# A change to a kernel

A Trainium2 kernel in raw Bass. Each change is traced through the code before it is run; then its result is given, and at the end why.

## The inputs

From the reference program:

~~~python
D_MODEL = 1024
BATCH = 1
SEQ = 256
DEPTH = 1
GRID_W = 64
CTX_LEN = 256
DN_HEADS = 8
DN_HEAD_DIM = 128
DN_WIDTH = DN_HEADS * DN_HEAD_DIM
SHORT_CONV = 5
CHUNK = 64
POOL_GROUPS = 4
POOL_WINDOWS = (2, 4, 8, 16)
POOL_WIDTH = D_MODEL
POOL_GROUP_DIM = POOL_WIDTH // POOL_GROUPS
D_MIX = DN_WIDTH + POOL_WIDTH
PROJ_SIZES = (3 * DN_WIDTH, 4 * DN_HEADS, DN_WIDTH, POOL_WIDTH, POOL_WIDTH)
D_PROJ = sum(PROJ_SIZES)
PROJ_SPLITS = tuple(int(s) for s in np.cumsum(PROJ_SIZES)[:-1])
EPS = 1e-6
DEPTH_2 = 2
N_MIXERS = 2
N_A = (DEPTH_2 + 1) // 2
N_B = DEPTH_2 // 2
N_MOD = 9
D_FF = 2816
CONV_DIM = D_MODEL
CONV_W = 3
MLA_HEADS = 8
QK_NOPE = 128
QK_ROPE = 64
QK_HEAD = QK_NOPE + QK_ROPE
V_HEAD = 128
Q_LORA = 256
KV_LORA = 128
ROPE_BASE = 10000.0
QK_SCALE = QK_HEAD ** -0.5
Q_BLOCK = 128
_drawn_inputs = setup_inputs
def setup_inputs(seed=0):
    out = dict(first_inputs(seed))
    for name, value in second_inputs(seed + 1).items():
        if name != "x":
            out[name + "_2"] = value
    return out
def setup_inputs(seed=0):
    import zlib
    import numpy as np
    out = dict(_drawn_inputs(seed))
    spreads = {}
    factors = {'b_mod': 4.547,
     'ctx_2': 4.112,
     'mla_g_qa_2': 8.0,
     'mla_g_kva_2': 6.451,
     'mla_g_q_2': 8.0,
     'mla_g_k_2': 8.0}
    for name, (base, spread) in spreads.items():
        noise = np.random.default_rng([zlib.crc32(name.encode()), seed]).standard_normal(out[name].shape)
        drawn = base * np.exp(spread * noise) if base else spread * noise
        out[name] = __import__('jax').numpy.asarray(drawn.astype(out[name].dtype))
    for name, factor in factors.items():
        out[name] = (out[name] * factor).astype(out[name].dtype)
    return out
~~~

## The kernel

This version passes the check below. Parts that the changes do not touch are left out, as marked.

~~~python
from contextlib import ExitStack
import numpy as np
import concourse.bass as bass
from concourse import mybir
F32 = mybir.dt.float32
F32R = mybir.dt.float32r
ACT = mybir.ActivationFunctionType
ALU = mybir.AluOpType
AX_X = mybir.AxisListType.X
P = 128
D = 1024
KT = D // P
L = 256
T = 2 * L
# ... lines 15 to 17 left out
HALF = FT // 2
EPS = 1e-6
CONV = 5
# ... lines 21 to 23 left out
NOPE, ROPE = 128, 64
QK_HEAD = NOPE + ROPE
TILES_PER_CHUNK = 8
CHUNK = TILES_PER_CHUNK * P
RING = 3
BANKS = 6
MOD_BANK, MISC_BANK = 6, 7
CH_IN = 0
N_IN = 51
CH_OUT = CH_IN + N_IN
N_OUT = 16
N_FFN = 2 * (2 * HALF + HALF * KT // TILES_PER_CHUNK)
CH_FFN = [CH_OUT + N_OUT, 0, 0, 0]
CH_SC = CH_FFN[0] + N_FFN
N_SC = 32
CH_FFN[1] = CH_SC + N_SC
CH_FFN[2] = CH_FFN[1] + N_FFN
CH_MLA = CH_FFN[2] + N_FFN
N_MLA = 17
CH_FFN[3] = CH_MLA + N_MLA
N_CHUNKS = CH_FFN[3] + N_FFN
AHEAD = 2
N_STREAM = N_CHUNKS + AHEAD + 1
OUT_ORDER = list(range(8, 16)) + list(range(8))
MOD_COLS = 2048
MOD_GROUPS = 11
MOD_TILES = MOD_COLS // P
# ... lines 51 to 65 stand in the diff
    NORM_GAIN = 0
    FINAL_GAIN = 8
    G_NORM = 16
    POOL_SCALE = 64
    DN_GAIN = 72
    CONV = 73
# ... lines 72 to 79 left out
    SEL = 226 + MOD_GROUPS * MOD_TILES + 24
    N = SEL + 7 + 32
# ... lines 82 to 106 left out
def mark_plan():
    stages = {}
    before = [0] * (N_CHUNKS + 1)
    groups_before = {}
    count = groups = 0
    def stage(name, first_chunk, sizes):
# ... lines 113 to 116 left out
        for n in sizes:
# ... lines 118 to 125 left out
            turn = n if isinstance(n, Together) else Together(1, n)
# ... lines 127 to 145 left out
        for half in range(2):
            stage(("ffn", n, half), CH_FFN[n] + half * N_FFN // 2,
                  [Together(FFN_FIRST, 8)] + [8] * (2 * HALF - FFN_FIRST) + [HALF] * KT)
    before[N_CHUNKS] = count
    return before, stages, groups_before
CHUNK_BEFORE, GROUP_DONE, GROUPS_BEFORE = mark_plan()
def two_block_kernel(nc, stream, modstream, tokens, ctx2, conds, cols_in, consts_in, rope_tab, count_in, out):
    ctx = ExitStack()
    def sem(name):
        return ctx.enter_context(nc.semaphore(name))
# ... lines 156 to 184 left out
    for d in (FWD, BWD):
        for room, names in (("inner", ("ac", "atc")), ("outer", ("xc", "xtc"))):
            for at, name in enumerate(names):
                W[d][name] = W[d][room][:, 2 * at:2 * at + 2, :].rearrange("p a b -> p (a b)")\
# ... lines 189 to 194 left out
    with Scope() as s:
# ... lines 196 to 199 left out
        qT = s("qT", [P, HEADS, L])
        v_tok = s("v_tok", [P, 4, HEADS, P])
        z_dn = s("z_dn", [P, HEADS, L])
        y_pool = s("y_pool", [P, KT, L])
        mod_raw = s("mod_raw", [P, 3, CHUNK])
        mod_row = s("mod_row", [P, 512])
# ... lines 206 to 211 stand in the diff
        gb_tok = s("gb_tok", [P, 4, 64])
        cum = s("cum", [P, 4, 16])
        e_cum = s("e_cum", [P, 4, 16])
        be_cum = s("be_cum", [P, 4, 16])
# ... lines 216 to 273 left out
    bank = [ctx.enter_context(nc.psum_tensor(f"bank{b}", [P, 512], F32)) for b in range(8)]
    raw_full = [sem(f"raw_full{i}") for i in range(RING)]
    mod_full = [sem(f"mod_full{i}") for i in range(2 * MOD_BLOCKS)]
    first_sq = [sem(f"first_sq{i}") for i in range(2)]
    recur_full = [sem(f"recur_full{i}") for i in range(RECUR_RING)]
    late_full = [sem(f"late_full{i}") for i in range(LATE_RING)]
# ... lines 280 to 288 left out
    linear_done = sem("linear_done")
    groups_read = sem("groups_read")
    cond_ready = sem("cond_ready")
    mod_used = sem("mod_used")
# ... lines 293 to 298 stand in the diff
    rstd_ready = sem("rstd_ready")
    rstd_spread = sem("rstd_spread")
    scaled = sem("scaled")
    norm_hi = sem("norm_hi")
# ... lines 303 to 307 left out
    dve_count = [0]
    dve_loop = [0]
    def C(i, rows=P):
        return consts[0:rows, i, :]
    def col(i, n=1):
        return cols[:, i:i + n]
# ... lines 314 to 324 left out
    def step(ins):
        dve_count[0] += 1
        ins.then_inc(dve_step, 1)
        nc.vector.wait_ge(dve_step, dve_loop[0] + dve_count[0])
    def load_chunk(sp, i, slot):
        sp.dma_start(w_raw[:, slot, :], stream[i]).then_inc(raw_full[slot], 16)
    def mod_where(p):
        g, q = p // MOD_PARTS, p % MOD_PARTS
        return (g, q // 2, q % 2) if g < MOD_GROUPS - 1 else (g, q, 0)
    def mod_buffer(p):
        if p < MOD_LATE:
            n, slot = divmod(p - MOD_EARLY, RECUR_RING)
            room = mod_raw[:, slot, :] if slot < 3 else w_raw[:, slot - 3, :]
            return room, recur_full[slot], 16 * (n + 1)
        n, slot = divmod(p - MOD_LATE, LATE_RING)
        return late[:, slot, :], late_full[slot], 16 * (n + 1)
    def load_mod(sp, p):
        g, k, half = mod_where(p)
        room, full, _ = mod_buffer(p)
        sp.dma_start(room, modstream[g * MOD_PARTS + 2 * k + half]).then_inc(full, 16)
    def load_block(sp, b, kh):
        for half_ in range(2):
            first = 2 * (KT // 2 * kh) + half_
# ... lines 348 to 353 stand in the diff
        load_mod(sp, MOD_LATE + q)
    def stream_loads(sp, first, last):
        while first < last and first % RING:
            sp.wait_ge(w_lo_ready, first - RING + 1)
            load_chunk(sp, first, first % RING)
            first += 1
        rounds = (last - first) // RING
        if rounds > 0:
            with sp.Fori(0, rounds) as r:
                for s_ in range(RING):
                    sp.wait_ge(w_lo_ready, r * RING + (first + s_ - RING + 1))
                    load_chunk(sp, r * RING + (first + s_), s_)
            first += rounds * RING
        while first < last:
            sp.wait_ge(w_lo_ready, first - RING + 1)
            load_chunk(sp, first, first % RING)
            first += 1
    IN_LOADS = N_IN + AHEAD + 1
    def sp_program(sp):
        sp.dma_start(cond[:], conds[:]).then_inc(cond_in, 16)
# ... lines 374 to 386 left out
        stream_loads(sp, RING, IN_LOADS)
        sp.wait_ge(normed, KT)
        sp.dma_start(h[:, :, L:T], ctx2[:]).then_inc(ctx2_in, 16)
        sp.wait_ge(mod_used, MOD_EARLY)
        for r in range(MOD_LATE - MOD_EARLY):
            if r == 3:
                sp.wait_ge(w_lo_ready, IN_LOADS)
            if r >= RECUR_RING:
                sp.wait_ge(mod_used, MOD_EARLY + r - RECUR_RING + 1)
            load_mod(sp, MOD_EARLY + r)
        sp.wait_ge(mod_used, MOD_LATE)
# ... lines 398 to 437 stand in the diff
        nc.gpsimd.tensor_tensor(w_lo[:, slot, :], w_raw[:, slot, :], w_hi[:, slot, :].bitcast(F32),
                                ALU.subtract).then_inc(w_lo_ready, 1)
    def low_halves(pool, first, last):
        with pool.Fori(0, (last - first) // RING) as r:
            for s_ in range(RING):
                low_half(pool, r * RING + (first + s_), s_)
    def pool_program(pool):
        before_recur = N_IN + AHEAD + 1
        assert before_recur % RING == 0
        low_halves(pool, 0, N_IN)
        low_half(pool, N_IN, N_IN % RING)
# ... lines 449 to 451 left out
        for i in range(N_STREAM - N_STREAM % RING, N_STREAM):
            low_half(pool, i, i % RING)
    def product3(pe, out_ap, tile, hi, lo, start, stop, before_low=None):
        slot, j = tile // TILES_PER_CHUNK % RING, tile % TILES_PER_CHUNK
# ... lines 456 to 458 left out
        if before_low is not None:
            before_low()
        return nc.tensor.matmul(out_ap, wh, lo, start=False, stop=stop)
    def linear(pe, key, sizes, first_chunk, rhs, width, group0=0, chunk_off=0, group_off=0,
               before=None, after=None):
        tile = first_chunk * TILES_PER_CHUNK
        first = group0
        for n in sizes:
            turn = n if isinstance(n, Together) else Together(1, n)
            for k in range(turn.k):
                for e in range(first, first + turn.groups):
# ... lines 470 to 480 left out
                    if tile % TILES_PER_CHUNK == 0 or k == turn.k - 1:
                        last.then_inc(linear_done, 1)
            first += turn.groups
            if after is not None:
                for e in range(first - turn.groups, first):
                    after(e)
    def mod_part(pe, p):
        g, k, half = mod_where(p)
        room, full, count = mod_buffer(p)
        pe.wait_ge(full, count)
        if p % MOD_PARTS == 0 and g:
            pe.wait_ge(mod_copied, MOD_BLOCKS + g - 1)
        for jj in range(2):
            j = 2 * half + jj
            which = 0 if g * MOD_COLS + j * 512 < 3 * D else 1
            last = nc.tensor.matmul(bank[MOD_BANK][32 * j:32 * j + 32, :], cond[:, which, k, :],
                                    room[:, jj * 512:(jj + 1) * 512],
                                    start=(k == 0), stop=(k == KT - 1))
        last.then_inc(mod_used, 1)
    def mod_turn(pe, g, b=MISC_BANK):
        pe.wait_ge(mod_copied, MOD_BLOCKS + g)
        pe.wait_ge(mod_ready, MOD_BLOCKS + g - 1)
        for t in range(4):
# ... lines 504 to 516 stand in the diff
        dve.wait_ge(mod_turned, MOD_BLOCKS + g)
        turned = bank[b][:].rearrange("p (b j c) -> p j b c", b=4, j=4)[:, :, :, 0:2]
        t0 = g * MOD_TILES
        bias = col(Cols.BIAS + t0, MOD_TILES).rearrange("p (j b) -> p j b", j=4)
        for c in range(2):
            ins = nc.vector.tensor_tensor(
                mods[:, t0:t0 + MOD_TILES, c].rearrange("p (j b) -> p j b", j=4),
                turned[:, :, :, c], bias, ALU.add)
            if c:
                ins.then_inc(mod_ready, 1)
    NORMS = [(Cols.NORM_GAIN, M_SHIFT, M_SCALE)]
# ... lines 528 to 532 left out
    def dve_gain(dve, i):
        gain, _, scale = NORMS[i]
        for c in range(2):
            last = nc.vector.scalar_tensor_tensor(gains[:, i, :, c], mods[:, scale:scale + KT, c], 1.0,
                                                  col(gain, KT), ALU.add, ALU.mult)
        return last
    def keep_busy(n, b):
        for _ in range(n):
# ... lines 541 to 574 left out
    def dve_norm(dve, i, m, width, before=None):
# ... lines 576 to 578 left out
        def low(k):
            dve.wait_ge(norm_hi, KT * i + k + 1)
            shift = NORMS[i][1]
            for c, s_ in sides(width):
                last = nc.vector.scalar_tensor_tensor(n_lo[:, k, s_], nt[:, k % 2, s_],
                                                      mods[:, shift + k, c:c + 1],
                                                      n_hi[:, k, s_].bitcast(F32), ALU.add, ALU.subtract)
            last.then_inc(normed, 1)
        for k in range(KT):
            if before is not None:
                before(k)
# ... lines 590 to 596 left out
            if k:
                low(k - 1)
        low(KT - 1)
    def turn_bank(key):
        return (GROUPS_BEFORE[key] + 5) % BANKS
    def dve_gate(dve, i):
# ... lines 603 to 621 stand in the diff
            act_rstd(act, m, width)
        if copied is not None:
            act_mod_copy(act, copied)
        shift = NORMS[i][1]
        for k in range(KT):
            act.wait_ge(scaled, KT * i + k + 1)
            for c, s_ in sides(width):
                last = nc.scalar.activation(n_hi[:, k, s_], nt[:, k % 2, s_], ACT.Identity,
                                            bias=mods[:, shift + k, c:c + 1])
            last.then_inc(norm_hi, 1)
    def dve_square(dve, k, s_):
# ... lines 633 to 640 left out
        ins = nc.vector.tensor_tensor(sq_acc[:, s_], sq_acc[:, s_], nt[:, k % 2, s_], ALU.add)
        if k == KT - 2:
            ins.then_inc(sq_ready, 1)
        else:
            step(ins)
    SQUARE_STEPS = 2 * (KT - 2)
    SQ_ROUND = {}
    def split_ahead(act, i, chunk_off=0, mark_off=0, turn_off=0):
        c = i + AHEAD
        act.wait_ge(raw_full[c % RING], 16 * (c // RING + 1) + turn_off)
        if i >= 1:
            act.wait_ge(linear_done, CHUNK_BEFORE[i] + mark_off)
        nc.scalar.copy(w_hi[:, c % RING, :], w_raw[:, c % RING, :]).then_inc(w_hi_ready, 1)
    def block_bank(b):
        return (MOD_BANK, 4)[b]
    def mod_block(pe, b, kh):
        pe.wait_ge(mod_full[2 * b + kh], 32)
        for k in range(KT // 2 * kh, KT // 2 * (kh + 1)):
            for q in range(4):
                half_, sub = divmod(q, 2)
# ... lines 661 to 663 left out
        last.then_inc(mod_used, MOD_PARTS // (2 * MOD_BLOCKS))
    def turn_block(pe, b):
        pe.wait_ge(mod_copied, b + 1)
# ... lines 667 to 687 left out
    def act_start(act):
        act.wait_ge(cond_in, 16)
        nc.scalar.activation(cond[:], cond[:], ACT.Silu).then_inc(cond_ready, 1)
# ... lines 691 to 695 left out
        for b in range(MOD_BLOCKS):
            act.wait_ge(mod_used, MOD_PARTS // MOD_BLOCKS * (b + 1))
            nc.scalar.copy(mod_row[:, b * L:(b + 1) * L], bank[block_bank(b)][:, 0:L]).then_inc(mod_copied, 1)
# ... lines 699 to 711 left out
    def dve_start(dve):
# ... lines 713 to 720 left out
        def low(k):
            dve.wait_ge(norm_hi, k + 1)
            for c, s_ in sides(T):
                last = nc.vector.scalar_tensor_tensor(n_lo[:, k, s_], nt[:, k % 2, s_], mods[:, shift + k, c:c + 1],
                                                      n_hi[:, k, s_].bitcast(F32), ALU.add, ALU.subtract)
            last.then_inc(normed, 1)
        def by_half(ap, b):
            return ap.rearrange("p (h t) -> p h t", h=2)[:, :, 4 * b:4 * b + 4].rearrange("p h (s t) -> p h s t", s=2)
        for b in range(MOD_BLOCKS):
            dve.wait_ge(mod_turned, b + 1)
            turned = bank[block_bank(b)][:, L:T].rearrange("p (t h s x) -> p h s t x", t=2, h=2, s=2)
            for c in range(2):
                ins = nc.vector.tensor_tensor(by_half(mods[:, 0:MOD_TILES, c], b), turned[:, :, :, :, c],
                                              by_half(col(Cols.BIAS, MOD_TILES), b), ALU.add)
            ins.then_inc(mod_ready, 1)
            dve.wait_ge(mod_ready, b + 1)
            for c in range(2):
                ins = nc.vector.scalar_tensor_tensor(gains[:, 0, 4 * b:4 * b + 4, c],
# ... lines 739 to 810 left out
        rows, first = (rk, 4 * hd) if kind == "k" else (rq, 2 * hd)
# ... lines 812 to 824 left out
    def pe_in(pe):
        operands = pe_operands(pe, 0)
        def before(g, k):
# ... lines 828 to 831 left out
            if (g, k) == (4, 0):
                pe.wait_ge(mod_ready, MOD_BLOCKS)
# ... lines 834 to 856 left out
        def after(g):
# ... lines 858 to 864 left out
        def full(g, k):
# ... lines 866 to 876 left out
        for n, (kind, e) in enumerate(IN_TAIL):
            if kind == "pool":
                linear(pe, "in", [2] * 4, CH_IN + TAIL + n, pooled, L, group0=group_of["pool", 4 * e],
                       before=wait_pooled, after=after_pool if e else None)
            else:
                linear(pe, "in", [8], CH_IN + TAIL + n, x_only, L, group0=group_of[kind, e],
                       after=after if n < 3 else None)
# ... lines 884 to 892 left out
    def act_in(act):
# ... lines 894 to 927 left out
        for i, groups in enumerate(IN_CHUNK_GROUPS):
            if i >= 2:
                split_ahead(act, i)
            for g in groups:
# ... lines 932 to 936 left out
                elif g <= 24:
# ... lines 938 to 941 left out
                    nc.scalar.activation(conv[:, ci % 2, 0:w], src[:, 0:w], ACT.Identity,
                                         scale=col(Cols.CONV + ci * CONV + CONV // 2)).then_inc(tap_done, 1)
# ... lines 944 to 974 left out
    def dve_in(dve):
# ... lines 976 to 986 left out
        for ci in range(24):
# ... lines 988 to 991 left out
            for j in (0, 1, 3, 4):
                by = j - CONV // 2
                to = slice(max(0, -by), L - max(0, by))
                of = slice(to.start + by, to.stop + by)
                ins = nc.vector.scalar_tensor_tensor(acc[:, :, to], src[:, :, of], col(Cols.CONV + ci * CONV + j),
# ... lines 997 to 999 left out
            ins.then_inc(groups_read, 1)
# ... lines 1001 to 1068 left out
        def pooled_difference(ui):
# ... lines 1070 to 1094 left out
            for r, (first, last) in enumerate(spans):
                ins = stt(r_[:, r], box_rows[:, r], 1.0 / (last - first), u[:, r], ALU.mult, ALU.subtract)
                if r < ROWS - 1:
                    step(ins)
            ins.then_inc(groups_read, 1)
# ... lines 1100 to 1127 left out
    g_cb, g_gram, g_kt, g_qk, g_at, g_p1, g_p2, g_p3, g_ks, g_vn, g_o, g_st = (
        sem(f"g_{n}") for n in ("cb", "gram", "kt", "qk", "at", "p1", "p2", "p3", "ks", "vn", "o", "st"))
    a_dec, a_qd, a_kt, a_at, a_t1, a_vn = (sem(f"a_{n}") for n in ("dec", "qd", "kt", "at", "t1", "vn"))
    d_gm, d_a, d_atc, d_at, d_pt, d_xm, d_xt, d_half, d_xf, d_rhs, d_vdec, d_state, d_o = (
        sem(f"d_{n}") for n in ("gm", "a", "atc", "at", "pt", "xm", "xt", "half", "xf", "rhs", "vdec", "state", "o"))
    p_mask, p_rhs, p_pt, p_qd, p_at = (sem(f"p_{n}") for n in ("mask", "rhs", "pt", "qd", "at"))
# ... lines 1134 to 1136 left out
    MOD_SLOTS = {"first": 2, "half": 3, "last": 3, "key": 4}
    mod_copies, mod_turns = {}, {}
    m = MOD_EARLY
    for r_ in range(len(ROUNDS)):
        for slot, n_parts in MOD_SLOTS.items():
            for m in range(m, m + n_parts):
                if m % MOD_PARTS == 2 and m >= 2 * MOD_PARTS:
                    mod_turns[r_, slot] = m // MOD_PARTS - 1
                if m % MOD_PARTS == MOD_PARTS - 1:
# ... lines 1146 to 1152 stand in the diff
        step_, hg = ROUNDS[r]
        return [(2 * r + d, d, TILE_ORDER[d][step_], slice(4 * hg, 4 * hg + 4), 3 * (1 - d),
                 slice(8 * d + 4 * hg, 8 * d + 4 * hg + 4)) for d in (FWD, BWD)]
    def tok(t):
        return slice(t * P, (t + 1) * P)
# ... lines 1158 to 1165 left out
    def packed(b, rows=slice(0, P), width=PAIR, at=0):
        return bank[b][rows, at:at + 4 * width].rearrange("p (j c) -> p j c", j=4)
    def upper(b, rows=slice(0, P), width=PAIR):
        return packed(b, rows, width, at=L)
# ... lines 1170 to 1206 left out
    def pe_recur(pe):
        parts = [MOD_EARLY]
# ... lines 1209 to 1330 left out
                        last = nc.tensor.matmul(upper(b0 + 1, blk(dst), BLK)[:, j], w["at"][blk(src), j, blk(dst)],
                                                w["xc"][blk(src), j, in_half(src)], start=True, stop=True)
# ... lines 1333 to 1355 left out
                    last = nc.tensor.matmul(upper(b0 + 1, hi)[:, j], w["at"][lo, j, hi], w["xc"][lo, j],
                                            start=True, stop=True)
# ... lines 1358 to 1393 left out
    def act_recur(act):
# ... lines 1395 to 1423 left out
        for r, (step_, hg) in enumerate(ROUNDS):
# ... lines 1425 to 1437 left out
            for n, d, t, hs, b0, gc in batches:
                act.wait_ge(g_at, n + 1)
                nc.scalar.copy(W[d]["at"][:], b4(b0)).then_inc(a_at, 1)
# ... lines 1441 to 1532 left out
    def dve_recur(dve):
# ... lines 1534 to 1541 left out
        def first_blocks(r, side):
# ... lines 1543 to 1551 left out
            tt(w["xc"], w["xc"], packed_ident.unsqueeze(1).to_broadcast([P, 4, PAIR]), ALU.add).then_inc(d_xm, 1)
# ... lines 1553 to 1562 left out
        def add_level(r, li, side):
# ... lines 1564 to 1566 left out
            tt(w["xc"], w["xc"], packed(b0 + 1), ALU.add).then_inc(d_xm, 1)
            dve.wait_ge(d_xm, nth(5, r, li, d))
            nc.vector.transpose(flat(w["xtc"]), flat(w["xc"])).then_inc(d_xt, 1)
        def outputs(r):
            step_ = ROUNDS[r][0]
            for n, d, t, hs, b0, gc in per_batch(r):
# ... lines 1573 to 1576 left out
                else:
                    dve.wait_ge(d_o, m - 3)
                    tt(o_sum[:, hs, tok(t)], o_sum[:, hs, tok(t)], b4(b0 + 2), ALU.add).then_inc(d_o, 1)
# ... lines 1580 to 1601 left out
        for r, (step_, hg) in enumerate(ROUNDS):
# ... lines 1603 to 1610 left out
            turned_groups(r, "first")
# ... lines 1612 to 1647 left out
            turned_groups(r, "half")
# ... lines 1649 to 1656 left out
            turned_groups(r, "last")
# ... lines 1658 to 1670 left out
            turned_groups(r, "key")
        outputs(len(ROUNDS) - 1)
        dve_mod_bias(dve, RECUR_LAST)
        dve.wait_ge(mod_ready, MOD_BLOCKS + RECUR_LAST)
    o_sq, o_summed, o_ms, o_rs, o_n, y_hi_ready, y_lo_ready = (
        sem(n) for n in ("o_sq", "o_summed", "o_ms", "o_rs", "o_n", "y_hi_ready", "y_lo_ready"))
# ... lines 1677 to 1684 left out
    FINAL_BANK = (GROUPS_BEFORE["ffn", 0, 0] + 5) % BANKS
# ... lines 1686 to 1688 left out
    def pe_out(pe):
        def before(g, k):
            if g == 0 and k % 2 == 0:
                pe.wait_ge(y_lo_ready, k // 2 + 1)
            if g == 7 and k % 4 == 0:
                square_sums(k // 4)
            if g:
# ... lines 1696 to 1702 stand in the diff
                    if i >= 2:
                        pe.wait_ge(o_n, i - 1)
                    for row in range(4 * i, 4 * i + 4):
                        last = nc.tensor.matmul(bank[(MOD_BANK, MISC_BANK)[i % 2]][:, row % 4 * P:(row % 4 + 1) * P],
                                                C(Const.IDENT, 2 * HEADS)[:, row:row + 1].to_broadcast([2 * HEADS, P]),
                                                o_rows, start=True, stop=True)
                    last.then_inc(o_bc, 1)
        def square_sums(k):
            pe.wait_ge(x_squared, k + 1)
            for t in (0, 1):
                nc.tensor.matmul(bank[MISC_BANK][32:34, 0:P], col(Cols.SEL + 7 - t, 2), x_sq[k][:, tok(t)],
                                 start=(k == t == 0), stop=(k == KT - 1 and t == 1))
                last = nc.tensor.matmul(bank[MISC_BANK][0:4, 0:P], col(Cols.SEL + 7 - t, 4), gained_sq[k][:, tok(t)],
                                        start=(k == t == 0), stop=False)
            return last
        for hd in range(HEADS):
            pe.wait_ge(o_sq, hd // 2 + 1)
            for t in (0, 1):
                row = 2 * hd + t
                last = nc.tensor.matmul(bank[MISC_BANK][0:2 * HEADS, 0:P], col(Cols.SEL + 7 - row, 2 * HEADS),
                                        o_squares[:, hd, tok(t)], start=(row == 0), stop=(row == 2 * HEADS - 1))
        last.then_inc(o_summed, 1)
# ... lines 1725 to 1731 stand in the diff
        pe.wait_ge(sq_ready, 2)
        for t in (2, 3):
            nc.tensor.matmul(bank[MISC_BANK][0:4, 0:P], col(Cols.SEL + 7 - t, 4), sq_acc[:, tok(t)],
                             start=False, stop=False)
# ... lines 1736 to 1744 stand in the diff
        for i in range(4):
            nc.gpsimd.tensor_tensor(y_pair(z_dn, i), y_pair(z_dn, i), o_pairs[i], ALU.mult).then_inc(o_gated, 1)
    SQUARES_AFTER = {13: (0, 1), 14: (2, 3, 4), 15: (5,), 16: (6, 7)}
    def act_out_stage(act):
        act.wait_ge(d_o, 8)
# ... lines 1750 to 1753 left out
        split_ahead(act, CH_OUT + 1)
        split_ahead(act, CH_OUT + 2)
        for i in range(4):
            split_ahead(act, CH_OUT + i + 3)
            act.wait_ge(o_n, i + 1)
            nc.scalar.copy(y_pair(y_hi, 4 + i), o_pairs[i]).then_inc(y_hi_ready, 1)
        for i in range(7, N_OUT + 1):
            split_ahead(act, CH_OUT + i)
            for k in SQUARES_AFTER.get(i, ()):
                act.wait_ge(groups_read, GROUPS_BEFORE["out"] + k + 1)
                nc.scalar.activation(x_sq[k], h[:, k, 0:L], ACT.Square)
                nc.scalar.activation(gained_sq[k], h[:, k, 0:L], ACT.Square, scale=col(Cols.FINAL_GAIN + k))\
# ... lines 1766 to 1769 left out
    def dve_out(dve):
        dve.wait_ge(d_o, 8)
        def pool_low(i):
            dve.wait_ge(y_hi_ready, i + 1)
            nc.vector.tensor_tensor(y_pair(y_lo, i), y_pair(y_pool, i), y_pair(y_hi, i).bitcast(F32),
                                    ALU.subtract).then_inc(y_lo_ready, 1)
# ... lines 1776 to 1784 left out
        def out_low(i):
            dve.wait_ge(y_hi_ready, 5 + i)
            nc.vector.tensor_tensor(y_pair(y_lo, 4 + i), o_pairs[i], y_pair(y_hi, 4 + i).bitcast(F32),
                                    ALU.subtract).then_inc(y_lo_ready, 1)
        for i in range(4):
            dve.wait_ge(o_gated, i + 1)
            dve.wait_ge(o_bc, i + 1)
            nc.vector.scalar_tensor_tensor(o_pairs[i], y_pair(z_dn, i), col(Cols.DN_GAIN),
                                           bank[(MOD_BANK, MISC_BANK)[i % 2]][:], ALU.mult, ALU.mult).then_inc(o_n, 1)
# ... lines 1794 to 1803 left out
        for kt in range(KT):
            g = GROUPS_BEFORE["out"] + kt
            dve.wait_ge(linear_done, GROUP_DONE["out"][kt])
            nc.vector.scalar_tensor_tensor(h[:, kt, 0:L], bank[g % BANKS][:, 0:L], mods[:, M_GATE + kt, 0:1],
                                           h[:, kt, 0:L], ALU.mult, ALU.add).then_inc(groups_read, 1)
# ... lines 1809 to 1811 left out
        step(nc.vector.tensor_scalar(norm_rows(L), bank[MISC_BANK][32:34, 0:P], 1.0 / D, EPS, ALU.mult, ALU.add))
# ... lines 1813 to 1815 left out
        step(nc.vector.tensor_scalar(norm_rows(T, 2), norm_rows(T, 2), 1.0 / D, EPS, ALU.mult, ALU.add))
# ... lines 1817 to 1820 left out
    MLA = (5, 6, 4, 0)
    MARKS = GROUP_DONE[("ffn", 0, 1)][-1] - GROUP_DONE[("ffn", 0, 0)][-1]
    HALF_CHUNKS, HALF_GROUPS = N_FFN // 2, 2 * HALF + KT
    def ffn_width(n):
        return T if n < 3 else L
    def pe_operands(pe, i):
        def before(g, k):
            if g:
                return None
            pe.wait_ge(norm_hi, KT * i + k + 1)
            return lambda: pe.wait_ge(normed, KT * i + k + 1)
        return before
    def pe_ffn(pe, n):
# ... lines 1834 to 1840 stand in the diff
                pe.wait_ge(mod_ready, MOD_BLOCKS + turned)
            if n == 0 and g == 5 and k == 0:
                pe.wait_ge(normed, KT * (i + 1))
            return operands(g, k)
        with pe.Fori(0, 2) as half:
            linear(pe, key, [Together(FFN_FIRST, KT)] + [KT] * (2 * HALF - FFN_FIRST), first,
                   lambda g, k: (n_hi[:, k, 0:w], n_lo[:, k, 0:w]), w,
                   chunk_off=half * HALF_CHUNKS, group_off=half * HALF_GROUPS, before=before_up)
            def before(g, k):
                if g == 2 * HALF:
                    pe.wait_ge(hid_lo, half * HALF + (hid0 + k + 1))
            linear(pe, key, [HALF] * KT, first + 2 * HALF, lambda g, k: (g_hi[:, k, 0:w], g_lo[:, k, 0:w]), w,
                   group0=2 * HALF, chunk_off=half * HALF_CHUNKS, group_off=half * HALF_GROUPS, before=before)
    def finished(chunk, together):
        return [] if chunk < together - 1 else list(range(together)) if chunk == together - 1 else [chunk]
    def act_ffn(act, n):
# ... lines 1857 to 1865 stand in the diff
                nc.scalar.copy(g_hi[:, f, 0:w], prod[:, f % 2, 0:w]).then_inc(hid_hi, 1)
            for j in range(HALF_CHUNKS):
                for g in finished(j, FFN_FIRST):
                    f = g // 2
                    if g >= 2 * HALF or g % 2:
                        continue
                    act.wait_ge(linear_done, half * MARKS + GROUP_DONE[key][g])
# ... lines 1873 to 1878 left out
                split_ahead(act, CH_FFN[n] + j + 1, mark_off=half * MARKS,
                            turn_off=half * (16 * HALF_CHUNKS // RING))
                if j == 2 * HALF - 1:
                    high(HALF - 1)
    def dve_residual(dve, key, g_first, gate, w, d, mark_off=0, group_off=0, squares=True):
        g = GROUPS_BEFORE[key] + g_first + d
        dve.wait_ge(linear_done, mark_off + GROUP_DONE[key][g_first + d])
        for c, s_ in sides(w):
            last = nc.vector.scalar_tensor_tensor(h[:, d, s_], bank[g % BANKS][:, s_], gates[:, gate, d, c:c + 1],
                                                  h[:, d, s_], ALU.mult, ALU.add)
        last.then_inc(groups_read, 1)
        if squares:
            dve.wait_ge(groups_read, group_off + (g + 1))
            dve_square(dve, d, slice(0, w))
    def dve_ffn(dve, n):
        i, m, gate, hid0 = FFNS[n]
        w, key = ffn_width(n), ("ffn", n, 0)
        g0 = GROUPS_BEFORE[key]
        def final_norm(k):
            step(nc.vector.scalar_tensor_tensor(h[:, k, 0:L], h[:, k, 0:L], col(Cols.FINAL_GAIN + k),
                                                bank[FINAL_BANK][:, 0:L], ALU.mult, ALU.mult))
        dve_norm(dve, i, m, w, before=None if n else final_norm)
        if n == 1:
            dve_mod_bias(dve, 8, turn_bank(key))
            dve.wait_ge(mod_ready, MOD_BLOCKS + 8)
            step(dve_gate(dve, 4))
            step(dve_gain(dve, 5))
        if n == 2:
            dve_mod_bias(dve, 9, turn_bank(key))
# ... lines 1908 to 1918 stand in the diff
            for f in range(HALF):
                g = g0 + 2 * f + 1
                dve.wait_ge(gate_ready, half * HALF + (hid0 + f + 1))
                dve.wait_ge(linear_done, half * MARKS + GROUP_DONE[key][2 * f + 1])
                if f >= 2:
                    dve.wait_ge(hid_lo, half * HALF + (hid0 + f - 1))
                nc.vector.tensor_tensor(prod[:, f % 2, 0:w], silu[:, f % 2, 0:w], bank[g % BANKS][:, 0:w],
# ... lines 1926 to 1937 stand in the diff
        operands = pe_operands(pe, i)
        def before_in(g, k):
            if g == 5 and k == 0:
                pe.wait_ge(mod_ready, MOD_BLOCKS + RECUR_LAST + 1)
            return operands(g, k)
        linear(pe, "sc", [Together(SC_FIRST, KT)] + [KT] * (24 - SC_FIRST), CH_SC,
               lambda g, k: (n_hi[:, k, :], n_lo[:, k, :]), T,
               before=before_in)
        def before(g, k):
            if g == 24:
                pe.wait_ge(hid_lo, hid0 + k + 1)
        linear(pe, "sc", [KT] * KT, CH_SC + 24, lambda g, k: (g_hi[:, k, :], g_lo[:, k, :]), T, group0=24,
               before=before)
# ... lines 1951 to 1957 stand in the diff
        for j in range(N_SC):
            for g in finished(j, SC_FIRST):
                ct = g // 3
                if g >= 24 or g % 3:
                    continue
                act.wait_ge(linear_done, GROUP_DONE["sc"][g])
                if ct >= 2:
                    act.wait_ge(groups_read, g0 + 3 * ct - 4)
                nc.scalar.copy(silu[:, ct % 2, :], bank[(g0 + g) % BANKS][:]).then_inc(gate_ready, 1)
                if ct:
                    high(ct - 1)
            split_ahead(act, CH_SC + j + 1)
            if j == 23:
                high(KT - 1)
    def dve_sc(dve):
        i, m, gate, hid0 = SC
        g0 = GROUPS_BEFORE["sc"]
        dve_norm(dve, i, m, T)
        dve_mod_bias(dve, RECUR_LAST + 1, turn_bank("sc"))
        dve.wait_ge(mod_ready, MOD_BLOCKS + RECUR_LAST + 1)
# ... lines 1978 to 1980 left out
        def low(ct):
            dve.wait_ge(hid_hi, hid0 + ct + 1)
            nc.vector.tensor_tensor(g_lo[:, ct, :], prod[:, ct % 2, :], g_hi[:, ct, :].bitcast(F32),
                                    ALU.subtract).then_inc(hid_lo, 1)
        for ct in range(KT):
            dve.wait_ge(gate_ready, hid0 + ct + 1)
            dve.wait_ge(linear_done, GROUP_DONE["sc"][3 * ct + 1])
            nc.vector.tensor_tensor(sc_pad[:, ct % 2, :, 1:1 + L],
                                    silu[:, ct % 2, :].rearrange("p (a t) -> p a t", a=2),
                                    bank[(g0 + 3 * ct + 1) % BANKS][:].rearrange("p (a t) -> p a t", a=2),
                                    ALU.mult).then_inc(groups_read, 2)
            dve.wait_ge(groups_read, g0 + 3 * ct + 2)
            for tap in range(3):
                src, wt = sc_pad[:, ct % 2, :, tap:tap + L], col(Cols.SC_CONV + 3 * ct + tap)
                if tap == 0:
                    step(nc.vector.tensor_scalar(conv_view, src, wt, None, ALU.mult))
                else:
                    step(nc.vector.scalar_tensor_tensor(conv_view, src, wt, conv_view, ALU.mult, ALU.add))
            dve.wait_ge(linear_done, GROUP_DONE["sc"][3 * ct + 2])
            if ct >= 2:
                dve.wait_ge(hid_lo, hid0 + ct - 1)
            nc.vector.tensor_tensor(prod[:, ct % 2, :], sc_conv[:], bank[(g0 + 3 * ct + 2) % BANKS][:],
# ... lines 2003 to 2008 stand in the diff
    l_sq, l_summed, l_ms, l_rs, l_scaled, l_hi, l_lo = (
        sem(f"lora_{n}") for n in ("sq", "summed", "ms", "rs", "scaled", "hi", "lo"))
    h_sq, h_summed, h_ms, h_rs, h_scaled, h_turned, h_bc, h_copied = (
        sem(f"head_{n}") for n in ("sq", "summed", "ms", "rs", "scaled", "turned", "bc", "copied"))
    rope_t, rope_turned, rope_done = (sem(f"rope_{n}") for n in ("t", "turned", "done"))
    s_ready, s_taken, s_max, s_exp, s_norm, s_turned, s_copied, s_out, s_out_hi, s_out_lo = (
        sem(f"att_{n}") for n in ("scores", "taken", "max", "exp", "norm", "turned", "copied", "out", "out_hi", "out_lo"))
# ... lines 2016 to 2022 left out
    def tab(at, n=L):
        return rope[:, at:at + n]
    def mla_done(g):
        return GROUP_DONE["mla"][g]
    def pe_mla(pe):
        i, m, _, _ = MLA
        g0 = GROUPS_BEFORE["mla"]
        pe_norm(pe, "mla", m, T, ("mla", 0))
        def latent_width(g):
            return L if g < 2 else T
        linear(pe, "mla", [Together(MLA_FIRST, KT)], CH_MLA,
               lambda g, k: (n_hi[:, k, 0:latent_width(g)], n_lo[:, k, 0:latent_width(g)]), latent_width,
               before=pe_operands(pe, i))
# ... lines 2036 to 2043 left out
        def wait_lora(g, k):
            if g == UQ + 1 and k == 0:
                pe.wait_ge(mod_ready, MOD_BLOCKS + 10)
# ... lines 2047 to 2065 left out
        linear(pe, "mla", [2] * 12, CH_MLA + 4, lambda g, k: (c_hi[:, k, 0:L], c_lo[:, k, 0:L]), L, group0=UQ,
               before=wait_lora)
# ... lines 2068 to 2072 left out
        linear(pe, "mla", [1] * 8, CH_MLA + 7, lambda g, k: (c_hi[:, 2, :], c_lo[:, 2, :]), T, group0=UK,
               before=wait_kv)
        pe.wait_ge(h_sq, 5)
        for j in range(4):
            for x in range(4):
                qt, e = divmod(x, 2)
                half_ = slice(e * ROPE, (e + 1) * ROPE)
# ... lines 2080 to 2119 left out
        nc.tensor.transpose(bank[MOD_BANK][:, 0:P], rq_rows, C(Const.IDENT)).then_inc(h_turned, 1)
# ... lines 2121 to 2134 left out
        def scores(p):
            for qt in range(2):
# ... lines 2137 to 2141 left out
                for e in range(2):
                    half_ = slice(e * ROPE, (e + 1) * ROPE)
# ... lines 2144 to 2185 left out
        linear(pe, "mla", [KT] * KT, CH_MLA + 9, lambda g, k: (n_hi[:, k, 0:L], n_lo[:, k, 0:L]), L, group0=WO,
               before=wait_out)
    def act_mla(act):
        i, m, _, _ = MLA
# ... lines 2190 to 2221 left out
        turned = bank[MOD_BANK][:, 0:P].rearrange("p (x j) -> p j x", x=4)[:, 0:4, :]
        nc.scalar.activation(q_unit[:].rearrange("p (j x) -> p j x", x=4), turned, ACT.Sqrt).then_inc(h_rs, 1)
# ... lines 2224 to 2232 left out
        def softmax(p):
            for x in range(4):
                act.wait_ge(s_max, 2 * p + x // 2 + 1)
                room = prob_rooms[p % 2][:, x, :]
# ... lines 2237 to 2260 left out
    def dve_mla(dve):
        i, m, gate, _ = MLA
# ... lines 2263 to 2265 left out
        dve.wait_ge(mod_ready, MOD_BLOCKS + 10)
# ... lines 2267 to 2292 left out
        nc.vector.tensor_scalar(kr[:], kr[:], col(Cols.G_K + 1), None, ALU.mult).then_inc(rope_t, 1)
# ... lines 2294 to 2308 left out
        nc.vector.tensor_scalar(q_raw, q_raw, col(Cols.G_Q + 1), None, ALU.mult).then_inc(rope_t, 1)
        nc.vector.tensor_scalar(q_nope, q_nope, qk_gain[:], None, ALU.mult).then_inc(h_scaled, 1)
        dve.wait_ge(h_summed, 5)
        nc.vector.tensor_scalar(rq_rows, bank[MOD_BANK][:, 0:P], QK_HEAD * EPS, None, ALU.add).then_inc(h_ms, 1)
        for p in range(2):
            part = q_raw[:, 2 * p:2 * p + 2, :]
            turned = probs[:, p, :].rearrange("p (a t) -> p a t", a=2)
# ... lines 2316 to 2320 left out
            nc.vector.tensor_tensor(part, part, turned, ALU.add).then_inc(h_scaled, 1)
# ... lines 2322 to 2332 left out
        def find_max(p):
            room = prob_rooms[p % 2]
            for qt in range(2):
                for e in range(2):
# ... lines 2337 to 2342 left out
                    nc.vector.tensor_tensor(room[:, x, :], bank[x][:], k_unit[:, hd, :], ALU.mult).then_inc(s_taken, 1)
# ... lines 2344 to 2349 left out
        def normalise(p):
            for qt in range(2):
# ... lines 2352 to 2354 left out
                for e in range(2):
                    x = 2 * qt + e
                    room = prob_rooms[p % 2][:, x, :]
                    nc.vector.tensor_scalar(room, room, ssum[:, p % 2, x:x + 1], None, ALU.mult).then_inc(s_norm, 1)
# ... lines 2359 to 2372 left out
    def store(sp):
        for d in range(KT):
            sp.wait_ge(groups_read, GROUPS_BEFORE[("ffn", 3, 1)] + 2 * HALF + d + 1)
# ... lines 2376 to 2379 left out
    def _(sp):
# ... lines 2381 to 2383 left out
    def _(pool):
        pool_program(pool)
    @block.tensor
    def _(pe):
# ... lines 2388 to 2398 left out
    def _(act):
# ... lines 2400 to 2410 left out
    def _(dve):
# ... lines 2412 to 2430 left out
def lay_out(i):
# ... lines 2432 to 2439 left out
    first = np.concatenate([_tiles(ab), _tiles(wk)])
# ... lines 2441 to 2443 left out
    def ffn(layer, n):
        t1, t3 = _tiles(i["ffn_w1_2"][layer, n]), _tiles(i["ffn_w3_2"][layer, n])
        t2 = _tiles(i["ffn_w2_2"][layer, n])
        for half in range(2):
# ... lines 2448 to 2492 left out
    for at, g in ((Cols.G_Q, i["mla_g_q_2"][0]), (Cols.G_K, i["mla_g_k_2"][0])):
# ... lines 2494 to 2538 left out
~~~

## The check

Each version is built for the chip and then run in the instruction-level simulator with its race detector on. The run must end, and the outputs must be finite and agree with the reference within bounds. A version can fail by a data race, a semaphore race, a deadlock, NaN or inf, wrong values, a read of memory that it has not written, or a refusal by the build. The simulator fills memory that was never written with NaN and refuses most reads of bytes that still belong to an earlier tile. The race detector takes semaphore waits and drains, with what follows from them, as order. Queue order serves between TensorE's matmuls and transposes, except in the row-tile case below; on another engine it does not order a compute instruction's write after an earlier compute instruction's read, whatever the distance. It also counts as data races, when nothing orders them, two engines on one PSUM bank and 32-partition quadrant, reads included; two matmuls from different row tiles of one tiling mode into one bank and quadrant; and two Pool instructions in which different Q7 cores both read or both write the same 16 partitions, the cores being counted from each operand's start partition. A wait on an engine's compute instruction covers its earlier compute instructions. Most reads of SBUF or PSUM bytes last written under another tensor's name are refused, padding included.

## Change 1, to the kernel above

~~~diff
--- before.py
+++ after.py
@@ -51,15 +51,13 @@
 MOD_PARTS = 2 * KT
 M_SHIFT, M_SCALE, M_GATE = 0, 8, 16
 MOD_ROUND = 12
-RECUR_RING, LATE_RING = 6, 9
+RECUR_RING, LATE_RING = 6, 4
 MOD_EARLY = MOD_PARTS
 MOD_BLOCKS = 2
 MOD_LATE = MOD_EARLY + 8 * MOD_ROUND
 MOD_END = MOD_PARTS * (MOD_GROUPS - 1) + MOD_PARTS // 2
-LATE_OUT = {10: 1, 11: 1, 12: 1, 13: 1}
-LATE_END = (3, 4, 3)
-LATE_TURNS = {("ffn", 0): (0, 0, 2, None), ("sc", 0): (4, 4, 3, 7), ("ffn", 1): (5, 0, 7, 8), ("ffn", 2): (5, 4, 0, 9), ("mla", 0): (4, 4, 0, 10)}
-IDLE = {("ffn", 2): (0, 0, 1), ("mla", 0): (0, 0, 1), ("ffn", 3): (4, 1, 1)}
+LATE_TURNS = {("sc", 0): 7, ("ffn", 1): 8, ("ffn", 2): 9, ("mla", 0): 10}
+IDLE = {("ffn", 0): (0, 0, 2), ("sc", 0): (1, 2, 1), ("ffn", 1): (1, 2, 1), ("ffn", 2): (1, 1, 1), ("mla", 0): (1, 1, 1), ("ffn", 3): (4, 1, 1)}
 def mod2(layer, vector):
     return 24 + 72 * layer + 8 * vector
 class Cols:
@@ -206,6 +204,7 @@
         cond = s("cond", [P, 2, KT, 32])
         with Scope() as s2:
             late = s2("late", [P, LATE_RING, CHUNK])
+            mod_sum = s2("mod_sum", [P, 2, MOD_COLS])
         with Scope() as s2:
             first_mods.append(s2("first_mods3", [P, KT, 512]))
         gb = s("gb", [64, T])
@@ -293,6 +292,7 @@
     mod_copied = sem("mod_copied")
     mod_turned = sem("mod_turned")
     mod_ready = sem("mod_ready")
+    mod_summed = sem("mod_summed")
     sq_ready = sem("sq_ready")
     sum_ready = sem("sum_ready")
     ms_ready = sem("ms_ready")
@@ -348,6 +348,15 @@
             sp.dma_start(first_mods[2 * b + half_][:, KT // 2 * kh:KT // 2 * (kh + 1), :],
                          modstream[first:first + KT:2, :, 512 * b:512 * (b + 1)].rearrange("k p c -> p k c"))\
                 .then_inc(mod_full[2 * b + kh], 16)
+    FFN_PARTS = {0: [list(range(1, 9))] * 2, 1: [list(range(1, 9))] * 2, 2: [[2, 4, 6, 8]] * 2, 3: [[], []]}
+    SC_PARTS = 2
+    late_due = []
+    for n_, first_ in ((0, CH_FFN[0]), (None, CH_SC), (1, CH_FFN[1]), (2, CH_FFN[2])):
+        if n_ is None:
+            late_due += [first_ + 3 * ct + 6 for ct in range(KT) for _ in range(SC_PARTS)]
+        else:
+            late_due += [first_ + half_ * (N_FFN // 2) + 2 * f + 3 for half_ in range(2) for f in FFN_PARTS[n_][half_]]
+    assert len(late_due) == MOD_END - MOD_LATE
     def load_late(sp, q):
         if q >= LATE_RING:
             sp.wait_ge(mod_used, MOD_LATE + q - LATE_RING + 1)
@@ -398,40 +407,13 @@
         for i in range(IN_LOADS, IN_LOADS + RING):
             load_chunk(sp, i, i % RING)
         sp.wait_ge(d_o, 8)
-        for q in range(7):
+        for q in range(LATE_RING):
             load_late(sp, q)
-        stream_loads(sp, IN_LOADS + RING, CH_OUT + 10)
-        sp.wait_ge(y_lo_ready, 8)
-        for q in (7, 8):
+        at = IN_LOADS + RING
+        for q in range(LATE_RING, MOD_END - MOD_LATE):
+            stream_loads(sp, at, late_due[q - LATE_RING] + 8)
+            at = late_due[q - LATE_RING] + 8
             load_late(sp, q)
-        stream_loads(sp, CH_OUT + 10, CH_OUT + 12)
-        q = LATE_RING
-        for i in range(12, 16):
-            load_late(sp, q)
-            q += 1
-            stream_loads(sp, CH_OUT + i, CH_OUT + i + 1)
-        stream_loads(sp, CH_OUT + 16, CH_FFN[0] + RING)
-        for q in range(q, MOD_PARTS):
-            load_late(sp, q)
-        q = MOD_PARTS
-        at = CH_FFN[0] + RING
-        for first, after, turn in ((CH_FFN[0], CH_SC, ("sc", 0)), (CH_SC, CH_FFN[1], ("ffn", 1)),
-                                   (CH_FFN[1], CH_FFN[2], ("ffn", 2)), (CH_FFN[2], CH_MLA, ("mla", 0))):
-            stream_loads(sp, at, first + 12)
-            at = first + 12
-            parts = sum(LATE_TURNS[turn][:3])
-            for q in range(q, q + min(parts, LATE_RING)):
-                load_late(sp, q)
-                stream_loads(sp, at, at + 1)
-                at += 1
-            q += 1
-            if parts > LATE_RING:
-                stream_loads(sp, at, after + RING)
-                at = after + RING
-                for q in range(q, q + parts - LATE_RING):
-                    load_late(sp, q)
-                q += 1
-        assert MOD_LATE + q == MOD_END
         stream_loads(sp, at, N_STREAM)
     def low_half(pool, i, slot):
         pool.wait_ge(w_hi_ready, i + 1)
@@ -504,13 +486,38 @@
             last = nc.tensor.transpose(bank[b][:, t * P:(t + 1) * P], mod_row[:, t * P:(t + 1) * P],
                                        C(Const.IDENT))
         last.then_inc(mod_turned, 1)
-    late_next = [MOD_LATE]
-    def late_parts(pe, n):
-        for _ in range(n):
-            mod_part(pe, late_next[0])
-            late_next[0] += 1
+    RECUR_LAST = MOD_LATE // MOD_PARTS - 1
+    late_next = [0]
+    def late_parts(dve, n):
+        for q in range(late_next[0], late_next[0] + n):
+            g, k, half_ = mod_where(MOD_LATE + q)
+            room, full, count = mod_buffer(MOD_LATE + q)
+            dve.wait_ge(full, count)
+            if k == 0:
+                dve.wait_ge(mod_copied, MOD_BLOCKS + g - 1)
+            else:
+                dve.wait_ge(mod_used, MOD_LATE + q - 1 + (g == MOD_GROUPS - 1))
+            for c in range(2):
+                to, by = mod_sum[:, c, half_ * CHUNK:(half_ + 1) * CHUNK], cond[:, 1, k, c:c + 1]
+                if k == 0:
+                    ins = nc.vector.tensor_scalar(to, room, by, None, ALU.mult)
+                else:
+                    ins = nc.vector.scalar_tensor_tensor(to, room, by, to, ALU.mult, ALU.add)
+            ins.then_inc(mod_used, 1)
+        late_next[0] += n
+    def late_sums(pe, g):
+        pe.wait_ge(mod_used, min(MOD_PARTS * (g + 1), MOD_END))
+        pe.wait_ge(mod_copied, MOD_BLOCKS + g - 1)
+        for q in range(4 if g < MOD_GROUPS - 1 else 2):
+            for c in range(2):
+                last = nc.tensor.matmul(bank[MOD_BANK][32 * q:32 * q + 32, :], col(Cols.SEL + 7 - c, 32),
+                                        mod_sum[:, c, 512 * q:512 * (q + 1)], start=(c == 0), stop=(c == 1))
+        last.then_inc(mod_summed, 1)
     def act_mod_copy(act, g):
-        act.wait_ge(mod_used, min(MOD_PARTS * (g + 1), MOD_END))
+        if g > RECUR_LAST:
+            act.wait_ge(mod_summed, g - RECUR_LAST)
+        else:
+            act.wait_ge(mod_used, MOD_PARTS * (g + 1))
         act.wait_ge(mod_turned, MOD_BLOCKS + g - 1)
         nc.scalar.copy(mod_row[:], bank[MOD_BANK][:]).then_inc(mod_copied, 1)
     def dve_mod_bias(dve, g, b=MISC_BANK):
@@ -603,19 +610,18 @@
         tile0, factor = GATES[i]
         return nc.vector.tensor_scalar(gates[:, i], mods[:, tile0:tile0 + KT, :], factor, None, ALU.mult)
     def pe_norm(pe, key, m, width, name, summed=True):
-        parts = LATE_TURNS.get(name, (0, 0, 0, None))
+        turned = LATE_TURNS.get(name)
         idle = IDLE.get(name, (0, 0, 0))
-        late_parts(pe, parts[0])
+        if turned is not None:
+            late_sums(pe, turned)
         if summed:
             keep_busy_until(pe, idle[0], GROUPS_BEFORE[key])
             norm_sum(pe, m, width)
-        late_parts(pe, parts[1])
         keep_busy_until(pe, idle[1], GROUPS_BEFORE[key])
         norm_spread(pe, m, width)
-        if parts[3] is not None:
+        if turned is not None:
             pe.wait_ge(groups_read, GROUPS_BEFORE[key])
-            mod_turn(pe, parts[3], turn_bank(key))
-        late_parts(pe, parts[2])
+            mod_turn(pe, turned, turn_bank(key))
         keep_busy_until(pe, idle[2], GROUPS_BEFORE[key])
     def act_norm(act, i, m, width, copied=None):
         if m not in (0, 2):
@@ -1146,7 +1152,6 @@
                     mod_copies[r_, slot] = m // MOD_PARTS
             m += n_parts > 0
     assert m == MOD_LATE
-    RECUR_LAST = MOD_LATE // MOD_PARTS - 1
     def b4(b):
         return bank[b][:].rearrange("p (j c) -> p j c", j=4)
     def per_batch(r):
@@ -1696,7 +1701,6 @@
                 return
             if k == 10:
                 pe.wait_ge(o_n, 3)
-            late_parts(pe, LATE_OUT.get(k, 0))
             if 2 <= k <= 3:
                 for i in (2 * k - 4, 2 * k - 3):
                     pe.wait_ge(o_rs, 1)
@@ -1725,7 +1729,6 @@
         pe.wait_ge(d_o, 8)
         linear(pe, "out", [Together(OUT_FIRST, 16)] + [16] * (8 - OUT_FIRST), CH_OUT,
                lambda g, k: (y_hi[:, k, :], y_lo[:, k, :]), L, before=before)
-        late_parts(pe, LATE_END[0])
         keep_busy_until(pe, 2, GROUPS_BEFORE["ffn", 0, 0])
         for k in range(4, KT):
             square_sums(k)
@@ -1736,9 +1739,7 @@
             last = nc.tensor.matmul(bank[MISC_BANK][0:4, 0:P], col(Cols.SEL + 7 - t, 4), nt[:, 1, tok(t)],
                                     start=False, stop=(t == 3))
         last.then_inc(sum_ready, 2)
-        late_parts(pe, LATE_END[1])
         norm_spread(pe, 1, L, FINAL_BANK)
-        late_parts(pe, LATE_END[2])
         keep_busy_until(pe, 2, GROUPS_BEFORE["ffn", 0, 0])
     def pool_out(pool):
         pool.wait_ge(d_o, 8)
@@ -1834,7 +1835,7 @@
         i, m, _, hid0 = FFNS[n]
         w, key, first = ffn_width(n), ("ffn", n, 0), CH_FFN[n]
         pe_norm(pe, key, m, w, ("ffn", n), summed=n > 0)
-        turned = LATE_TURNS.get(("ffn", n), (None,))[-1]
+        turned = LATE_TURNS.get(("ffn", n))
         operands = pe_operands(pe, i)
         def before_up(g, k):
             if turned is not None and g == 5 and k == 0:
@@ -1857,9 +1858,7 @@
         i, m, _, hid0 = FFNS[n]
         w, key = ffn_width(n), ("ffn", n, 0)
         g0 = GROUPS_BEFORE[key]
-        act_norm(act, i, m, w, LATE_TURNS.get(("ffn", n), (None,))[-1])
-        if n == 0:
-            act_mod_copy(act, RECUR_LAST + 1)
+        act_norm(act, i, m, w, LATE_TURNS.get(("ffn", n)))
         with act.Fori(0, 2) as half:
             def high(f):
                 act.wait_ge(groups_read, half * HALF_GROUPS + (g0 + 2 * f + 2))
@@ -1908,11 +1907,8 @@
             dve.wait_ge(mod_ready, MOD_BLOCKS + 9)
             step(dve_gain(dve, 6))
         squares = n < 3
-        steps = SQUARE_STEPS if squares else 0
-        before = dve_count[0]
-        with dve.Fori(0, 2) as half:
-            dve_loop[0] = half * steps
-            def low(f):
+        for half in range(2):
+            def low(f, half=half):
                 dve.wait_ge(hid_hi, half * HALF + (hid0 + f + 1))
                 nc.vector.tensor_tensor(g_lo[:, f, 0:w], prod[:, f % 2, 0:w], g_hi[:, f, 0:w].bitcast(F32),
                                         ALU.subtract).then_inc(hid_lo, 1)
@@ -1926,12 +1922,11 @@
                                         ALU.mult).then_inc(groups_read, 2)
                 if f:
                     low(f - 1)
+                if f in FFN_PARTS[n][half]:
+                    late_parts(dve, 1)
             low(HALF - 1)
             for d in range(KT):
                 dve_residual(dve, key, 2 * HALF, gate, w, d, half * MARKS, half * HALF_GROUPS, squares)
-        dve_loop[0] = 0
-        assert dve_count[0] - before == steps
-        dve_count[0] += steps
     def pe_sc(pe):
         i, m, _, hid0 = SC
         pe_norm(pe, "sc", m, T, ("sc", 0))
@@ -1951,7 +1946,7 @@
     def act_sc(act):
         i, m, _, hid0 = SC
         g0 = GROUPS_BEFORE["sc"]
-        act_norm(act, i, m, T)
+        act_norm(act, i, m, T, RECUR_LAST + 1)
         def high(ct):
             act.wait_ge(groups_read, g0 + 3 * ct + 3)
             nc.scalar.copy(g_hi[:, ct, :], prod[:, ct % 2, :]).then_inc(hid_hi, 1)
@@ -2003,6 +1998,7 @@
                                     ALU.mult).then_inc(groups_read, 1)
             if ct:
                 low(ct - 1)
+            late_parts(dve, SC_PARTS)
         low(KT - 1)
         for d in range(KT):
             dve_residual(dve, "sc", 24, gate, T, d)
~~~

### Trace

**Step 1. Hunks in order.**
- Constants: `LATE_RING` 9→4. `LATE_TURNS` becomes key→group. `IDLE` gains entries. `LATE_OUT` and `LATE_END` go.
- SBUF: `mod_sum [P,2,2048]` beside `late`.
- Semaphore `mod_summed` added.
- `FFN_PARTS`, `SC_PARTS`, `late_due` added.
- SP: late parts and chunks interleaved by `late_due`. The wait on `y_lo_ready` goes.
- `late_parts` moves from PE to DVE and writes `mod_sum`. `late_sums` on PE writes bank 6. `act_mod_copy` waits `mod_summed`.
- `pe_norm`, `pe_out`: late parts removed.
- `RECUR_LAST` defined earlier.
- `act_ffn`, `act_sc`: group 7 copy moves into `act_sc`.
- `dve_ffn`: `Fori` becomes a Python loop, with parts inserted. `dve_sc`: two parts per `ct`.

**Step 2. Counts.** KT=8, so MOD_PARTS=16, MOD_LATE=16+96=112, MOD_END=160+8=168, which gives 56 late parts. `late_due` holds 16 (ffn 0) + 16 (sc) + 16 (ffn 1) + 8 (ffn 2) = 56, so the assert holds. RECUR_LAST=6. Group 7 is q 0..15 (ffn 0), group 8 is 16..31 (sc), group 9 is 32..47 (ffn 1), group 10 is 48..55 (ffn 2). The turns at sc, ffn 1, ffn 2 and mla each follow their stage.

**Step 3. Space and aliasing.** Old `late` took 9·4 KiB = 36 KiB. Now `late` takes 16 KiB and `mod_sum` 2·2048·4 = 16 KiB, 32 KiB together, so the scope shrinks. `mod_sum` appears to sit on old slots 4..7. Does anything still use those bytes? Slots 4..6 were formerly overwritten after `d_o` 8, slot 7 after `y_lo_ready` 8. The first DVE write is in ffn 0, after `dve_out`, where DVE waited `d_o` 8 and, before the last `out_low`, `y_hi_ready` and `o_gated`. The removed wait loses nothing, because SP no longer loads slots 7 and 8. The old buffer also lived until the mla norm, the same end as `mod_sum`. The `Scope` body is left out.

**Step 4. First write of each sum.** For q=0,1 `mod_where` gives k=0, halves 0 and 1. `tensor_scalar` writes `mod_sum[:, c, half_*1024:(half_+1)*1024]` for both c, so all 2048 columns are initialised before k=1 reads them. Group 10 returns `(g, q, 0)`: only columns 0..1023 are written, and `late_sums` runs `range(2)`, reading columns 0..1023. No unwritten byte is read.

**Step 5. DVE read after write.** The Trainium skill's Vector engine page says DRAIN does not make this safe without a semaphore. q=2 waits `mod_used >= MOD_LATE + 1`: part 0, same half, is complete. A middle trip, q=21 (g=8, k=2, half 1), waits 112+20, so parts 0..19 are complete, including q=19 with the same half. For g=10 the predecessor is q-1: q=49 waits 112+49, so part 48 is complete. The last, q=55, waits 167, which is part 54. The increment is on c=1 and covers c=0. The same waits order the write after the previous part's read.

**Step 6. Cross-engine reuse of `mod_sum`.** Part 16 (k=0, g=8) waits `mod_copied` ≥ 9. ACT's copy of group 7 waited `mod_summed` ≥ 1, attached to PE's last matmul of `late_sums(7)`. PE's reads are therefore complete. Groups 9 and 10 chain likewise. Part 0 waits `mod_copied` 8, the group 6 copy, which itself waited `mod_used` 112. PE's increments of `mod_used` therefore all precede DVE's, and no threshold can be met by a mixture. That wait also covers ACT's earlier Silu on `cond`.

**Step 7. Late ring.** q≥4 waits `MOD_LATE + q - 3`: q=4 waits 113, part 0 consumed. q=55 waits 164, part 51 consumed. Its semaphore count is 16·14 on slot 3, and slot 3's previous DMA was already waited for by part 51. Never are two DMAs in flight on one `late_full`.

**Step 8. Arithmetic and PE operands.** `cond[:,1,k,c:c+1]` is a [P,1] scalar. For g≥2 the old `which` was 1, so index 1 agrees. The selector `col(SEL + 7 - c, 32)` spans SEL+7..SEL+38 for c=0, and N = SEL+39, so it stays in range. `square_sums` uses the same column for row t, with the unit column at SEL+7. Whether SEL+8..38 are zero is left out, but nonzero values there would only matter in row 1, for c=0. Existing 16-wide uses starting at SEL+7 for row 0 require SEL+8 to be zero, and that closes row 1. Rows 2..31 are dropped by `[:, :, :, 0:2]`.

**Step 9. Accumulation and bank 6.** Each q writes quadrant q with start at c=0 and stop at c=1, back to back. The PSUM page puts a clear on one bank and the written quadrants only, so no quadrant disturbs another. `late_sums` waits the previous `mod_copied`, so ACT's read of bank 6 has ended. The last DVE reader in `out`, pair i=2, is covered by PE's `o_n` 3 at k=10. Norm sums and spreads formerly ran amid an open accumulation in bank 6, so they do not target it. For group 10 rows 64..127 keep group 9's finite values.

**Step 10. Can SP starve the stream?** N_FFN=66, CH_FFN[0]=67. The first due is 67+2+3=72, so chunks 57..79 load, then q=4 waits part 0. Part 0 follows f=1, needing chunks near 70, and those are loaded. In the other direction, part 4 at f=5 needs load 4, which needs chunk 79, hence the split of 76 and PE finished before chunk 74 (group 7). DVE at f=5 has read through group 11, so PE is not held.
For sc, parts at `ct` need loads issued after chunk 3(ct-2)+6+7 = 3ct+7. That needs PE through 3ct+1, and DVE has already consumed group 3ct+2. Repeated dues give empty `stream_loads`. For ffn 2 half 1, f=2 depends on half 0, f=2, which is long past. `late_due` is monotone. No cycle appears.

**Step 11. Copies and turns.** In `act_sc` the group 7 copy comes after `act_rstd` and before `norm_hi`. PE issues `late_sums(7)` before `norm_sum`, needing `mod_used` 128 from ffn 0 only. `mod_turn` then waits `mod_copied` 9 and `mod_ready` 8. DVE's bias for 7 follows `dve_norm`, and PE waits `mod_ready` 9 at g=5. Part 16 comes after the copy. The `act_mla` call is left out.

**Step 12. Unrolled DVE loop.** Formerly one traced half counted 12 steps, then 12 more were added. Now both halves count 12 each with `dve_loop` 0, giving the same values. `half` is an int and `low` binds it by default. The `sq_ready` increment at `k == KT - 2` stays one per half.

**Step 13. Idle matmuls.** New `IDLE` counts for ffn 0, sc and ffn 1 call `keep_busy_until`, whose body is left out. `pe_out` already calls it with the ffn 0 key and ffn 3 uses all three positions, but that does not prove the bank choice for sc and ffn 1. Nothing printed shows a conflict.

**Step 14. Weighing.** No fault was found. The riskiest access is DVE's restart of `mod_sum` at k=0 against PE's reads, closed by `dve.wait_ge(mod_copied, MOD_BLOCKS + g - 1)` together with `act.wait_ge(mod_summed, g - RECUR_LAST)`. The remaining doubt is the unseen `keep_busy_until` and the scope placement. The forecast is that the version passes.

Verdict before the run: it passes the check (chance of passing: 84 in 100).

### Result

The version passed the check. It also gave the right result on a Trainium2 chip.

## Why change 1 passed

A near version failed with a data race:

~~~text
RaceCondition: Single-core race (core 0)
WRITE(late) without proper synchronization with prior op READ(o_sum) which is DVE instruction #688, but this WRITE is only synchronized with DVE instructions through #685. The current op is SDMA packets on HWDGE queue of SP (qSPDynamicHW) engines 0,1,2,3,4,5,6,7,8,9,10,11,12,13,14,15 (#172 on engine 0).
Prior Instruction I-16418 : DVE TensorTensor wait:S[d_o]>=8 out=[dt.float32@qT_set:[[2048, 128], [1, 512]]] in=[dt.float32@o_sum_set:[[2048, 128], [1, 512]], dt.float32@o_sum_set:[[2048, 128], [1, 512]]] op=AluOpType.mult  update:S[o_sq]++1
[cut]
~~~

From that version to this one:

~~~diff
--- before.py
+++ after.py
@@ -204,6 +204,6 @@
         cond = s("cond", [P, 2, KT, 32])
         with Scope() as s2:
+            late = s2("late", [P, LATE_RING, CHUNK])
             mod_sum = s2("mod_sum", [P, 2, MOD_COLS])
-            late = s2("late", [P, LATE_RING, CHUNK])
         with Scope() as s2:
             first_mods.append(s2("first_mods3", [P, KT, 512]))
~~~

The weak spot is the placement of the two buffers. SP starts `late` loads right after `sp.wait_ge(d_o, 8)`, and the `y_lo_ready` wait that guarded old slots 7 and 8 is gone. `late = s2("late", ...)` stands before `mod_sum`, so its four 4 KiB slots take the place of old slots 0..3, which the passing kernel also loaded after `d_o` 8. `mod_sum` takes the next 16 KiB, old slots 4..7.

The near version swaps these two lines. `late` then likely covers old slots 4..7, so slot 3 lands where old slot 7 was. The message confirms the overlap: the HWDGE write to `late` meets DVE #688, I-16418. That instruction reads `o_sum`, itself waits `d_o>=8` and increments `o_sq`, while SP is synchronised only through #685. `d_o` 8 cannot cover a read issued after it.

In this version DVE writes the later bytes, first in ffn 0. Queue order alone would not order that write. For the square reads the order comes from DVE's earlier `dve.wait_ge(o_bc, i + 1)`: PE waited `o_sq` for all heads before those broadcasts, so these reads are complete. The later reads of `o_pairs`, in case they lie there too (its definition is left out), are covered by PE's `y_lo_ready` waits in group 0 of `out` and DVE's `linear_done` waits after them.

The rule comes from the check: a wait on an engine's compute instruction covers it and its earlier compute instructions, not later ones.

The trace in hindsight. The forecast was right. Step 3 decided it: 16 KiB of `late`, `mod_sum` on old slots 4..7, and SP no longer loading slots 7 and 8. It named the aliasing only with "appears" and did not ask what the reverse order of the two lines would do. Its `y_hi_ready` wait does cover the square reads, since ACT's copy follows `o_n`.

Steps 8 (selector zeros), 11 (`act_mla`), 12 ("one per half") and 13 (`keep_busy_until`) rested partly on left-out lines. The pass settles steps 3 and 13 for the checker, and the correct chip result agrees. Step 14 ranked PE's reads of `mod_sum` as riskiest; the near run shows that buffer placement was at least as fragile.

To carry over. When a change shrinks a DMA ring, adds a neighbour in the same scope and drops a wait, map each slot onto the bytes it now covers. Check that the wait before its first load covers the last read of the old data there, not merely that data's producer.
